# A change to a kernel

A Trainium2 kernel in Tile. Each change is traced through the code before it is run; then its result is given, and at the end why.

## The inputs

From the reference program:

~~~python
D_MODEL = 2048
BATCH = 1
SEQ = 256
DEPTH = 1
DEC_BATCH = 8
DEC_SEQ = 1
PAST_LEN = 2048
PAGE_SIZE = 128
POOL_WIDTH = D_MODEL // 4
POOL_WINDOWS = (2, 4, 8, 16)
POOL_GROUPS = len(POOL_WINDOWS)
POOL_GROUP_DIM = POOL_WIDTH // POOL_GROUPS
POOL_BUF = max(POOL_WINDOWS) - 1
LRU_WIDTH = D_MODEL // 2
LRU_BLOCKS = 8
LRU_BLOCK_DIM = LRU_WIDTH // LRU_BLOCKS
LRU_CONV = 4
LRU_C = 8.0
CONF_WIDTH = D_MODEL // 4
CONF_CONV = 31
D_FF = 4 * D_MODEL
N_BRANCH = 3
IN_COLS = POOL_WIDTH + 2 * LRU_WIDTH + 2 * CONF_WIDTH
EPS = 1e-6
kernel_name = "hybrid_pool_rglru_conformer_step"
~~~

The reference program's inputs, by name, type and shape:

~~~text
x_prompt: float32 [1, 256, 2048]
x_sample: float32 [8, 1, 2048]
state_pool: float32 [1, 8, 15, 512]
state_lru_conv: float32 [1, 8, 3, 1024]
state_lru_h: float32 [1, 8, 1024]
state_conf_conv: float32 [1, 8, 30, 512]
g_mix: float32 [1, 2048]
w_in: float32 [1, 2048, 3584]
w_pool_grp: float32 [1, 4, 128, 128]
pool_scale: float32 [1, 512]
w_pool_br: float32 [1, 512, 2048]
w_lru_conv: float32 [1, 4, 1024]
b_lru_conv: float32 [1, 1024]
w_lru_a: float32 [1, 8, 128, 128]
b_lru_a: float32 [1, 1024]
w_lru_x: float32 [1, 8, 128, 128]
b_lru_x: float32 [1, 1024]
lru_lambda: float32 [1, 1024]
w_lru_br: float32 [1, 1024, 2048]
w_conf_conv: float32 [1, 31, 512]
b_conf_conv: float32 [1, 512]
g_conf: float32 [1, 512]
b_conf: float32 [1, 512]
w_conf_br: float32 [1, 512, 2048]
w_gate: float32 [1, 2048, 6144]
b_gate: float32 [1, 6144]
w_out: float32 [1, 2048, 2048]
g_mlp: float32 [1, 2048]
w_up: float32 [1, 2048, 8192]
w_down: float32 [1, 8192, 2048]
g_final: float32 [2048]
~~~

## The kernel

This version passes the check below. Parts that the changes do not touch are left out, as marked.

~~~python
from contextlib import ExitStack
import numpy as np
import concourse.bass as bass
import concourse.tile as tile
from concourse import mybir
from concourse._compat import with_exitstack
F32 = mybir.dt.float32
F32R = mybir.dt.float32r
BF16 = mybir.dt.bfloat16
AF = mybir.ActivationFunctionType
ALU = mybir.AluOpType
AX = mybir.AxisListType
P = 128
D = 2048
TP = 256
TS = 8
N = TP + TS
KD = D // P
EPS = 1e-6
LN_EXP = "natural_log_exp_and_others"
ROOT = "abs_reciprocal_sqrt_and_small"
GELU_C = 1.5957691216057308
GELU_K = 0.044715
_PARAMS = [("pool_scale", 4), ("w_lru_conv", 32), ("b_lru_conv", 8), ("b_lru_a", 8),
           ("b_lru_x", 8), ("lru_lambda", 8), ("w_conf_conv", 124), ("b_conf_conv", 4), ("g_conf", 4),
           ("b_conf", 4), ("b_gate", 48), ("g_mlp", 16), ("g_final", 16), ("count", 16)]
PCOL, _at = {}, 0
for _n, _c in _PARAMS:
    PCOL[_n] = (_at, _at + _c)
    _at += _c
NPAR = _at
S_POOL, S_LC, S_CC, S_H = 0, 512, 768, 1760
S_IN = 1824
O_POOL, O_LC, O_CC, O_H = 1824, 1884, 1908, 2028
S_OUT = 2036
CH = 1024
NRAW = 6
NHI = 4
LRU_AT = ((4, 2), (4, 3), (4, 5), (4, 6))
WARM = 30
AHEAD = 3
EARLY = 2
WIDE = 4
ROW = N + CH
def weight_plan():
    groups = [("w_lru_in", 0, 2 * WIDE, 0)] + [("w_in", WIDE, KD - WIDE, m) for m in (1, 2)]
    groups += [("w_in", 0, 16, m) for m in (0, 3, 4, 6, 5)]
    for g in range(4):
        groups += [("w_gate", 0, 16, t) for t in ((0, 4, 1), (5,), (2, 6), (3, 7))[g]]
        groups += [("w_pool_br", 0, 4, g), ("w_lru_br", 0, 8, g)]
    groups += [("w_gate", 0, 16, 8 + g) for g in range(3)]
    groups += [("w_conf_br", 0, 4, 0), ("w_gate", 0, 16, 11)]
    groups += [("w_conf_br", 0, 4, g) for g in range(1, 4)]
    groups += [("w_out", 0, 16, m) for m in range(4)]
    for q in range(4):
        groups += [("w_up", 0, 16, q * 4 + m) for m in range(4)]
        groups += [("w_down", q * 16, 16, m) for m in range(4)]
    chunks = []
    for gi, (name, _, k, m) in enumerate(groups):
        for c in range(k // 2):
            chunks.append(("wide" if name == "w_lru_in" else "dense", gi, c, CH))
            if name == "w_in" and (m, c) in LRU_AT:
                chunks.append(("lru", LRU_AT.index((m, c)), 0, 512))
            if (name, m) == ("w_gate", 0) and c == 3:
                chunks += [("grp", 0, 0, 512), ("none", 0, 0, 0)]
    return groups, chunks
@with_exitstack
def hybrid_step(ctx: ExitStack, tc: tile.TileContext, head_in, x_in, par_in, st_in, wall, y_out, st_out):
    nc = tc.nc
    cpool = ctx.enter_context(tc.tile_pool(name="cpool", bufs=1))
    psum = ctx.enter_context(tc.tile_pool(name="psum", bufs=8, space=bass.MemoryType.PSUM))
    ctx.enter_context(tc.manual_schedule())
    def f(ap):
        return ap.bitcast(F32)
    raw = cpool.tile([P, NRAW, CH], F32, name="raw")
    whi = cpool.tile([P, NHI, CH], F32R, name="whi")
    wlo = cpool.tile([P, NHI, CH], F32R, name="wlo")
    qtmp = cpool.tile([P, 16 * N], F32, name="qtmp", tag="Q")
    first = cpool.tile([P, KD + EARLY * ROW], F32, name="first")
    early = first[:, KD:].rearrange("p (k c) -> p k c", k=EARLY)
    X = cpool.tile([P, KD, N], F32, name="X")
    A = cpool.tile([P, 32, N], F32R, name="A")
    B = [cpool.tile([P, 8, N], F32, name=f"tmp{i}", tag=f"B{i}") for i in range(4)]
    L = cpool.tile([P, 16, N], F32R, name="L", tag="L")
    G = cpool.tile([P, 24, N], F32, name="G")
    par = cpool.tile([P, NPAR], F32, name="par")
    st = cpool.tile([P, S_OUT], F32, name="st")
    rstd = cpool.tile([P, N], F32, name="rstd")
    ones = cpool.tile([P, P], F32, name="ones")
    ones_r = cpool.tile([P, P], F32R, name="ones_r")
    parts = cpool.tile([P, N], F32R, name="parts")
    fold = cpool.tile([P // 2, N], F32, name="fold")
    eps = cpool.tile([P, 1], F32, name="eps")
    sp = cpool.tile([P, 16], F32, name="sp")
    gfin = cpool.tile([P, KD], F32, name="gfin")
    def pv(name, i=None, n=1):
        a, b = PCOL[name]
        return par[:, a:b] if i is None else par[:, a + i:a + i + n]
    def acc():
        return psum.tile([P, 512], F32, name="acc", tag="acc")
    Gf = G.rearrange("p a n -> p (a n)")
    pext = qtmp[:, 2900:2900 + 4 * (15 + TP)].rearrange("p (g n) -> p g n", g=4)
    vext = B[3].rearrange("p a n -> p (a n)")[:, 8 * N - 4 * (30 + TP):].rearrange("p (g n) -> p g n", g=4)
    done = set()
    groups, chunks = weight_plan()
    n_pairs = len(chunks) // 2
    def dma_pair(p):
        s = (2 * p) % NRAW
        if p >= n_pairs:
            return
        if chunks[2 * p][3] == chunks[2 * p + 1][3] == CH:
            nc.sync.dma_start(raw[:, s:s + 2, :], wall[p].rearrange("p (a c) -> p a c", a=2))
        else:
            for h in range(2):
                if chunks[2 * p + h][3]:
                    dma_part(2 * p + h, 0, chunks[2 * p + h][3])
    def dma_part(c, a, b):
        nc.sync.dma_start(raw[:, c % NRAW, a:b], wall[c // 2, :, c % 2 * CH + a:c % 2 * CH + b])
    def dma_x(a, b):
        nc.sync.dma_start(X[:, a:b, :], x_in[:, a - EARLY:b - EARLY, :])
    def dma_first(a, b):
        nc.sync.dma_start(first[:, a:b], head_in[:, a:b])
    def x_tiles(a, b):
        return early[:, a:b, :N] if b <= EARLY else X[:, a:b, :]
    def split(j, a=0, b=CH):
        if j >= len(chunks) or not chunks[j][3]:
            return
        h, lo = whi[:, j % NHI, :], wlo[:, j % NHI, :]
        s = slice(a, min(b, chunks[j][3]))
        r = early[:, j, N + s.start:N + s.stop] if j < EARLY else raw[:, j % NRAW, s]
        nc.scalar.copy(h[:, s], r)
        nc.vector.tensor_tensor(lo[:, s], r, f(h[:, s]), op=ALU.subtract)
    def sent(x):
        return x.rearrange("p (t j) -> p j t", t=2)
    def halves(x):
        return x.rearrange("p (t j) -> p t j", t=2)
    def res(ps):
        return ps[:, :N].rearrange("p (j t) -> p t j", t=2)
    def spread(prompt, sample, ps, f):
        r, h = res(ps), N // 2
        for d, a, t in ((prompt[:, :h], r[:, 0, :], slice(0, h)), (prompt[:, h:], r[:, 1, :TP - h], slice(h, TP)),
                        (sample, r[:, 1, TP - h:], slice(TP, N))):
            nc.vector.tensor_tensor(d, a, f[:, t], op=ALU.mult)
    def mm3(ps, whi_t, wlo_t, xh, xl, first, last):
        xh, xl = sent(xh), sent(xl)
        nc.tensor.matmul(ps[:, :N], whi_t, xh, start=first, stop=False)
        nc.tensor.matmul(ps[:, :N], whi_t, xl, start=False, stop=False)
        nc.tensor.matmul(ps[:, :N], wlo_t, xh, start=False, stop=last)
    queues = {"lru": [], "pool": [], "conf": []}
    ready_at = dict.fromkeys(queues, 0)
# ... lines 151 to 153 left out
    delayed = []
    def stage(q, eng, cost, fns, gap=1):
        queues[q].append([eng, cost, list(fns), gap])
    def need(q, flag):
        queues[q].append(flag)
    def mark(q, flag):
        stage(q, "none", 0.0, [lambda: done.add(flag)], 0)
    def later(n, fn):
        delayed.append((now[0] + n, fn))
    def run_bg():
        if "lru" in done:
            income.update(act=1.3, dve=1.0)
        for item in [d for d in delayed if d[0] <= now[0]]:
            delayed.remove(item)
            item[1]()
        for e in credit:
            credit[e] = min(credit[e], 0.5 * income[e]) + income[e]
        for q, todo in queues.items():
            while todo and ready_at[q] <= now[0]:
                if isinstance(todo[0], str):
                    if todo[0] not in done:
                        break
                    todo.pop(0)
                    continue
                eng, cost, fns, gap = todo[0]
                if eng != "none" and credit[eng] < min(cost, income[eng]):
                    break
                fns.pop(0)()
                if eng != "none":
                    credit[eng] -= cost
                if not fns:
                    todo.pop(0)
                    ready_at[q] = now[0] + gap
    def spend(**kw):
        for e, c in kw.items():
            credit[e] -= c
    def root_seed(dst, ps, scale, load=True):
        if load:
            nc.scalar.preload_act_table_set(LN_EXP)
        nc.scalar.activation(dst, ps, AF.Ln, bias=eps, scale=scale)
        nc.scalar.activation(dst, dst, AF.Exp, scale=-0.5)
    def inverse_root(dst, ps, scale, t, load=True):
        root_seed(dst, ps, scale, load)
        nc.vector.tensor_tensor(t, dst, dst, op=ALU.mult)
        nc.vector.scalar_tensor_tensor(t, ps, EPS / scale, t, op0=ALU.add, op1=ALU.mult)
        nc.vector.tensor_scalar(t, t, -0.5 * scale, 1.5, op0=ALU.mult, op1=ALU.add)
        nc.vector.tensor_tensor(dst, dst, t, op=ALU.mult)
    UP, LOW = slice(0, P // 2), slice(P // 2, P)
    def sum_mm():
        ps = acc()
        nc.tensor.matmul(ps[:, :N], ones_r, parts, start=True, stop=True)
        return ps
    def rms_fold(total):
        nc.scalar.copy(fold, total[LOW])
        nc.vector.tensor_tensor(fold, total[UP], fold, op=ALU.add)
    def rms_rest():
        nc.vector.tensor_tensor(parts[LOW], fold, f(parts[UP]), op=ALU.subtract)
    def rms_parts(total):
        rms_fold(total)
        nc.scalar.copy(parts[UP], fold)
        rms_rest()
        spend(dve=0.8, act=0.8)
    def rms_close(load=True):
        ps = sum_mm()
        inverse_root(rstd, ps[:, :N], 1.0, G[:, 9, :], load)
        spend(dve=1.4, act=0.8)
    def split_scaled(hi, lo, x, g, dve=False):
        if dve:
            nc.vector.tensor_scalar(hi, x, g, None, op0=ALU.mult)
# ... lines 223 to 225 left out
    def split_plain(hi, lo, x):
        nc.scalar.copy(hi, x)
        nc.vector.tensor_tensor(lo, x, f(hi), op=ALU.subtract)
# ... lines 229 to 246 left out
    def x_tile(k):
        split_scaled(A[:, k, :], A[:, 16 + k, :], x_tiles(k, k + 1)[:, 0, :], first[:, k:k + 1], k < 1)
    def x_squares(j):
        t = sq4 if j == 0 else G[:, 4 * (j % 2):4 * (j % 2) + 4, :]
        for a, b in ((0, EARLY), (EARLY, 4)) if j == 0 else ((0, 4),):
            nc.scalar.activation(t[:, a:b, :], x_tiles(4 * j + a, 4 * j + b), AF.Square)
        spend(act=1.1)
        def add():
            nc.vector.tensor_tensor(sq4, sq4, t, op=ALU.add)
            spend(dve=1.25)
        if j:
            later(1, add)
    def x_sum():
        nc.vector.tensor_tensor(sq4[:, 0:2, :], sq4[:, 0:2, :], sq4[:, 2:4, :], op=ALU.add)
        nc.vector.tensor_tensor(sq4[:, 0, :], sq4[:, 0, :], sq4[:, 1, :], op=ALU.add)
        spend(dve=1.2)
    def x_rms():
        rms_close(False)
        later(0, lru_x_scale)
# ... lines 266 to 270 left out
        nc.scalar.activation(w, t0, AF.Exp, scale=-1.0)
# ... lines 272 to 274 left out
        eng = nc.gpsimd
        eng.tensor_tensor(t0, w, t1, op=ALU.mult)
        eng.tensor_tensor(t1, t0, t0, op=ALU.mult)
# ... lines 278 to 282 left out
        eng.tensor_tensor(t2, t2, t0, op=ALU.mult)
        eng.tensor_tensor(t2, t2, t4, op=ALU.add)
# ... lines 285 to 290 left out
    XC = G[:, 0:8, :]
    CT = G[:, 12:16, :]
    SG = G[:, 16:20, :]
    VC = G[:, 20:24, :]
    W = 15 + TP
    TM, GEL, RA, _ = B
    H = RA
    l_at = []
    def LH(s):
        if not l_at:
            l_at.append(cpool.tile([P, 16, N], F32R, name="LH", tag="L"))
        return l_at[0][:, s, :]
    def two(c):
        return slice(2 * c, 2 * c + 2)
    def lru_x_copy(ct, ps):
        nc.scalar.copy(halves(CT[:, ct, :]), res(ps))
        spend(act=0.42)
# ... lines 308 to 310 left out
        spend(dve=1.4)
        later(1, lambda: lru_conv(range(4)))
    def lru_x_evac(ct, ps):
        spread(el[:, ct, 3:], st_lc[:, ct, :, 3], ps, rstd)
        spend(dve=0.5)
    def lru_conv(cts):
        w0 = PCOL["w_lru_conv"][0]
        cs = slice(cts[0], cts[0] + len(cts))
        def first(ct):
            w = w0 + 4 * ct + 3
            nc.scalar.activation(XC[:, ct, :TP], el[:, ct, 3:], AF.Identity, bias=pv("b_lru_conv", ct),
                                 scale=par[:, w:w + 1])
        tap = (RA[:, cs, :TP], GEL[:, cs, :TP], SG[:, :, :TP])
        def product(ct, k):
            w = w0 + 4 * ct + k
            nc.scalar.activation(tap[k][:, ct - cts[0], :], el[:, ct, k:k + TP], AF.Copy, scale=par[:, w:w + 1])
        def gather(k):
            nc.vector.tensor_tensor(XC[:, cs, :TP], XC[:, cs, :TP], tap[k], op=ALU.add)
# ... lines 329 to 337 left out
        def products():
            wb = pv("w_lru_conv").rearrange("p (c k) -> p c k", c=8)[:, :, None, :].to_broadcast([P, 8, 8, 4])
            nc.gpsimd.tensor_tensor(tmp, st_lc, wb, op=ALU.mult)
            nc.gpsimd.tensor_copy(st[:, O_LC:O_LC + 24].rearrange("p (c k) -> p c k", c=8), el[:, :, TP:TP + 3])
        def sums():
            nc.vector.tensor_reduce(xs, tmp, op=ALU.add, axis=AX.X)
            nc.vector.tensor_tensor(xs, xs, pv("b_lru_conv")[:, :, None].to_broadcast([P, 8, 8]), op=ALU.add)
        stage("lru", "pool", 1.0, [products])
        stage("lru", "dve", 0.5, [sums])
    def stage_split(q, n, hi, lo, x, gap=1):
        stage(q, "act", 0.65, [lambda i=i: nc.scalar.copy(hi(i), x(i)) for i in range(n)])
        stage(q, "dve", 0.71, [lambda i=i: nc.vector.tensor_tensor(lo(i), x(i), f(hi(i)), op=ALU.subtract)
                               for i in range(n)], gap)
    def lo_two(t, at=8):
        return lambda c: t[:, at + 2 * c:at + 2 * c + 2, :]
    def hi_two(t):
        return lambda c: t[:, 2 * c:2 * c + 2, :]
# ... lines 355 to 365 left out
        spend(act=1.0)
        if ct % 2:
            def times():
                nc.vector.tensor_tensor(XC[:, ct - 1:ct + 1, :], XC[:, ct - 1:ct + 1, :], TM[:, ct - 1:ct + 1, :],
                                        op=ALU.mult)
                spend(dve=0.71)
            later(1, times)
    def lru_tail():
        S = []
        def scratch():
            S.append(cpool.tile([P, 16, N], F32, name="lscr", tag="L")[:, 0:8, :])
        def tanh(ct):
            nc.scalar.activation(TM[:, ct, :], RA[:, ct, :], AF.Tanh, scale=sp[:, ct:ct + 1])
        def decay(ct):
            nc.scalar.activation(RA[:, ct, :], RA[:, ct, :], AF.Exp, scale=sp[:, 8 + ct:9 + ct])
        def reset():
            nc.gpsimd.memset(TM[:, :, 0:1], 1.0)
            nc.gpsimd.memset(RA[:, :, 0:1], 0.0)
        def root(c):
            if not S:
                scratch()
            nc.scalar.activation(S[0][:, two(c), :], TM[:, two(c), :], AF.Sqrt)
        def wide(c, dst, x):
            nc.vector.scalar_tensor_tensor(dst[:, two(c), :], RA[:, two(c), :], 1.0, x[:, two(c), :],
                                           op0=ALU.add, op1=ALU.mult)
        def a_of(c):
            nc.vector.tensor_scalar(TM[:, two(c), :], TM[:, two(c), :], -1.0, 1.0, op0=ALU.mult, op1=ALU.add)
        def times(c):
            nc.vector.tensor_tensor(RA[:, two(c), :], RA[:, two(c), :], XC[:, two(c), :], op=ALU.mult)
        def scan(ct):
            nc.vector.tensor_tensor_scan(H[:, ct, :TP], TM[:, ct, :TP], RA[:, ct, :TP], 0.0,
                                         op0=ALU.mult, op1=ALU.add)
# ... lines 398 to 415 left out
    def gel_evac(ct, ps):
        assert "conv" in done
        nc.vector.tensor_tensor(halves(GEL[:, ct, :]), res(ps), halves(rstd), op=ALU.mult)
        spend(dve=0.4)
    def gelu(c0):
        cs = (c0, c0 + 1)
        def times(c, dst, t):
            nc.vector.tensor_tensor(dst[:, two(c), :], dst[:, two(c), :], t[:, two(c), :], op=ALU.mult)
        def act(c, src, func, **kw):
            nc.scalar.activation(TM[:, two(c), :], src[:, two(c), :], func, **kw)
# ... lines 426 to 431 left out
    def cb_evac(ct, ps):
        nc.vector.tensor_tensor(halves(SG[:, ct, :]), res(ps), halves(rstd), op=ALU.mult)
        spend(dve=0.43)
        if ct == 3:
            later(1, lambda: nc.scalar.activation(SG, SG, AF.Sigmoid))
            later(2, scaled)
    def scaled():
        nc.vector.tensor_tensor(SG, SG, rstd[:, None, :].to_broadcast([P, 4, N]), op=ALU.mult)
        spend(dve=1.25)
    def ca_evac(ct, ps):
        spread(vext[:, ct, 30:], st_cc[:, ct, :, 30], ps, SG[:, ct, :])
        spend(dve=0.5)
    def conf():
        wc = PCOL["w_conf_conv"][0]
        g4 = range(4)
        def start(ct):
            nc.scalar.activation(VC[:, ct, :TP], vext[:, ct, 30:], AF.Identity, bias=pv("b_conf_conv", ct),
                                 scale=par[:, wc + 31 * ct + 30:wc + 31 * ct + 31])
        def product(ct, k, dst):
            w = wc + 31 * ct + k
            nc.scalar.activation(dst[:, ct, :TP], vext[:, ct, k:k + TP], AF.Copy, scale=par[:, w:w + 1])
        def gather(src):
            nc.vector.tensor_tensor(VC[:, :, :TP], VC[:, :, :TP], src[:, :, :TP], op=ALU.add)
        tmp = CT.rearrange("p c n -> p (c n)")[:, :992].rearrange("p (c b k) -> p c b k", c=4, b=8)
        vs = VC[:, :, TP:N]
        def products():
            wb = pv("w_conf_conv").rearrange("p (c k) -> p c k", c=4)[:, :, None, :].to_broadcast([P, 4, 8, 31])
            nc.gpsimd.tensor_tensor(tmp, st_cc, wb, op=ALU.mult)
            nc.gpsimd.tensor_copy(st[:, O_CC:O_CC + 120].rearrange("p (c k) -> p c k", c=4), vext[:, :, TP:TP + 30])
        def sums():
            nc.vector.tensor_reduce(vs, tmp, op=ALU.add, axis=AX.X)
            nc.vector.tensor_tensor(vs, vs, pv("b_conf_conv")[:, :, None].to_broadcast([P, 4, 8]), op=ALU.add)
        def total(src):
            nc.gpsimd.tensor_tensor(CT[:, 0:2, :], src[:, 0:2, :], src[:, 2:4, :], op=ALU.add)
            nc.gpsimd.tensor_tensor(CT[:, 0, :], CT[:, 0, :], CT[:, 1, :], op=ALU.add)
        kept = []
        def ones_mm():
            kept.append(sum_mm())
        def cut(gap):
            stage(q, "act", 0.4, [lambda: rms_fold(CT[:, 0, :])], 0)
            stage(q, "act", 0.4, [lambda: nc.scalar.copy(parts[UP], fold)], 0)
            stage(q, "dve", 0.8, [rms_rest], gap)
        def wide(i):
            return CT[:, i, None, :].to_broadcast([P, 2, N])
        def act(ct):
            nc.scalar.activation(SG[:, ct, :], VC[:, ct, :], AF.Sigmoid, bias=pv("b_conf", ct), scale=pv("g_conf", ct))
        def affine(ct):
            nc.vector.tensor_scalar(VC[:, ct, :], VC[:, ct, :], pv("g_conf", ct), pv("b_conf", ct),
                                    op0=ALU.mult, op1=ALU.add)
        def mul(ct):
            nc.gpsimd.tensor_tensor(VC[:, ct, :], VC[:, ct, :], SG[:, ct, :], op=ALU.mult)
# ... lines 483 to 513 left out
    def pool_evac(gi, ps):
        spread(pext[:, gi, 15:], st_po[:, gi, :, 15], ps, rstd)
        spend(dve=0.5)
    Sa = qtmp[:, 0:4 * W].rearrange("p (g n) -> p g n", g=4)
    Sb = qtmp[:, 4 * W:7 * W].rearrange("p (g n) -> p g n", g=3)
    DU = G[:, 8:12, :]
    q_at = []
    def Q(s):
        if not q_at:
            q_at.append(cpool.tile([P, 16, N], F32R, name="Q", tag="Q"))
        return q_at[0][:, s, :]
    def pooling():
        def part(i, g0):
            return (pext, Sa, Sb, Sa, Sb)[i][:, g0 - (i in (2, 4)):, :]
# ... lines 528 to 532 left out
        def rows():
            nc.gpsimd.tensor_copy(st[:, O_POOL:O_POOL + 60].rearrange("p (c k) -> p c k", c=4),
                                  pext[:, :, TP:TP + 15])
        def diff(gi):
# ... lines 537 to 540 left out
            nc.vector.scalar_tensor_tensor(d[:, 16:TP], s[:, 16:], 1.0 / w, u[:, 16:], op0=ALU.mult, op1=ALU.subtract)
            nc.vector.scalar_tensor_tensor(s[:, :16], pv("count"), 1.0 / w, s[:, :16], op0=ALU.max, op1=ALU.mult)
            nc.vector.tensor_tensor(d[:, :16], s[:, :16], u[:, :16], op=ALU.subtract)
            us = st_po[:, gi, :, 15]
# ... lines 545 to 548 left out
        stage("pool", "dve", 0.8, [lambda gi=gi: diff(gi) for gi in range(4)])
        stage_split("pool", 2, lambda c: Q(slice(2 * c, 2 * c + 2)), lambda c: Q(slice(8 + 2 * c, 10 + 2 * c)), lambda c: DU[:, 2 * c:2 * c + 2, :])
        mark("pool", "pool")
    def grp_mm(c):
        assert "pool" in done
        hi, lo = whi[:, c % NHI, :], wlo[:, c % NHI, :]
        for gi in range(4):
            s = slice(gi * P, (gi + 1) * P)
            ps = acc()
            mm3(ps, hi[:, s], lo[:, s], Q(gi), Q(8 + gi), True, True)
            nc.scalar.activation(halves(DU[:, gi, :]), res(ps), AF.Copy, scale=pv("pool_scale", gi))
        stage_split("pool", 2, lambda c: Q(slice(2 * c, 2 * c + 2)), lambda c: Q(slice(8 + 2 * c, 10 + 2 * c)), lambda c: DU[:, 2 * c:2 * c + 2, :])
        mark("pool", "grp")
    M = []
    def bpart(k):
        if not M:
            M.extend(cpool.tile([P, 8, N], F32R, name=f"xn2{i}", tag=f"B{i}") for i in range(4))
        return M[k // 8][:, k % 8, :], M[2 + k // 8][:, k % 8, :]
    def gate_tile(br, g, m):
        if br == 2:
            return G[:, 4 * g + m, :]
        if br and g % 2:
            return GEL[:, m, :]
        return G[:, g % 2 * 8 + br * 4 + m, :]
    def partial(k):
        return (TM if k < 8 else RA)[:, k % 8, :]
    def gate_evac(br, g, m, ps):
        assert {"b_term", "grp"} <= done and (br != 1 or g % 2 == 0 or "lru" in done) and ("conf" in done or br < 2 or g < 3)
        t = gate_tile(br, g, m)
        nc.vector.tensor_tensor(halves(t), res(ps), halves(rstd), op=ALU.mult)
        def rest():
            nc.scalar.activation(t, t, AF.Sigmoid, bias=pv("b_gate", br * 16 + g * 4 + m))
            spend(act=0.5)
        spend(dve=0.43)
        later(1 + m // 2, rest)
    def branch_evac(br, g, m, ps):
        assert "grp" in done and (br < 1 or "lru" in done) and (br < 2 or "conf" in done)
        t = gate_tile(br, g, m)
        k = g * 4 + m
        nc.vector.tensor_tensor(halves(t), res(ps), halves(t), op=ALU.mult)
        spend(dve=0.43)
        if br == 1:
            nc.gpsimd.tensor_tensor(partial(k), t, gate_tile(0, g, m), op=ALU.add)
            spend(pool=0.8)
        if br == 2:
            nc.gpsimd.tensor_tensor(t, t, partial(k), op=ALU.add)
            spend(pool=0.8)
            later_split(A[:, k, :], A[:, 16 + k, :], t, 1 if g else 2 + m // 2)
    def later_split(hi, lo, x, n):
        def one():
            nc.scalar.copy(hi, x)
            spend(act=0.4)
        def other():
            nc.vector.tensor_tensor(lo, x, f(hi), op=ALU.subtract)
            spend(dve=0.35)
        later(n, one)
        later(n + 1, other)
    sq2 = G[:, 20, :]
    def out_evac(m, ps):
        nc.vector.tensor_tensor(halves(X[:, m, :]), halves(x_tiles(m, m + 1)[:, 0, :]), res(ps), op=ALU.add)
        spend(dve=0.4)
        hi, lo = bpart(m)
        def one():
            nc.scalar.activation(hi, X[:, m, :], AF.Copy, scale=pv("g_mlp", m))
            square_add(m)
            spend(act=0.8)
        def other():
            nc.vector.scalar_tensor_tensor(lo, X[:, m, :], pv("g_mlp", m), f(hi),
                                           op0=ALU.mult, op1=ALU.subtract)
            spend(dve=0.35)
        later(m % 4 // 2, one)
        later(m % 4 // 2 + 1, other)
        if m == KD - 1:
            later(3, lambda: rms_parts(sq2))
            later(4, rms_close)
    def square_add(m, add=True):
        t = sq2 if m == 0 else G[:, 21 + m % 3, :]
        nc.scalar.activation(t, X[:, m, :], AF.Square)
        if m and add:
            nc.gpsimd.tensor_tensor(sq2, sq2, t, op=ALU.add)
    def hid(q, k):
        if q % 2 == 0:
            return A[:, k, :], A[:, 16 + k, :]
        return LH(k), Q(k)
    def up_evac(q, m, ps):
        hi, lo = hid(q, m)
        t = G[:, m % 8, :]
        nc.vector.scalar_tensor_tensor(halves(t), res(ps), 0.0, halves(rstd), op0=ALU.max, op1=ALU.mult)
        spend(dve=0.4)
        def one():
            nc.scalar.activation(t, t, AF.Square)
            nc.scalar.copy(hi, t)
            spend(act=0.8)
        def other():
            nc.vector.tensor_tensor(lo, t, f(hi), op=ALU.subtract)
            spend(dve=0.35)
        later(1 + m % 4 // 2, one)
        later(2 + m % 4 // 2, other)
    def half(h):
        return slice(h * (N // 2), (h + 1) * (N // 2))
    def down_evac(q, m, ps):
        if (q, m) == (3, KD - 1):
            for h in range(2):
                nc.vector.tensor_tensor(X[:, m, half(h)], X[:, m, half(h)], res(ps)[:, h, :], op=ALU.add)
                nc.vector.tensor_tensor(G[:, 11, half(h)], X[:, m, half(h)], X[:, m, half(h)], op=ALU.mult)
            return
        nc.vector.tensor_tensor(halves(X[:, m, :]), halves(X[:, m, :]), res(ps), op=ALU.add)
        spend(dve=0.4)
        if q == 3:
            def rest():
                square_add(m, m < KD - 2)
                nc.scalar.activation(X[:, m, :], X[:, m, :], AF.Copy, scale=gfin[:, m:m + 1])
            later(0 if m >= KD - 4 else 1 + m % 4 // 2, rest)
    def group(gi):
        name, k0, _, m = groups[gi]
        if name == "w_in":
            def rhs(i):
                return A[:, i, :], A[:, 16 + i, :]
            fn = {0: pool_evac, 1: lru_x_copy, 2: lambda c, p: lru_x_evac(4 + c, p), 3: gel_evac,
                  4: lambda c, p: gel_evac(4 + c, p), 5: ca_evac, 6: cb_evac}[m]
            return rhs, fn
        if name == "w_gate":
            return (lambda i: (A[:, i, :], A[:, 16 + i, :])), (lambda c, p: gate_evac(m // 4, m % 4, c, p))
        if name == "w_pool_br":
            assert "grp" in done
            return (lambda i: (Q(i), Q(8 + i))), (lambda c, p: branch_evac(0, m, c, p))
        if name == "w_lru_br":
            assert "lru" in done
            return (lambda i: (LH(i), LH(8 + i))), (lambda c, p: branch_evac(1, m, c, p))
        if name == "w_conf_br":
            assert "conf" in done
            return (lambda i: (Q(4 + i), Q(12 + i))), (lambda c, p: branch_evac(2, m, c, p))
        if name == "w_out":
            return (lambda i: (A[:, i, :], A[:, 16 + i, :])), (lambda c, p: out_evac(m * 4 + c, p))
        if name == "w_up":
            return bpart, (lambda c, p: up_evac(m // 4, (m % 4) * 4 + c, p))
        q = k0 // 16
        return (lambda i: hid(q, i)), (lambda c, p: down_evac(q, m * 4 + c, p))
    def after(gi):
        name, _, _, m = groups[gi]
        if name == "w_in":
            if m == 2:
# ... lines 691 to 694 left out
                mark("lru", "xc")
            elif m == 5:
                conf()
            elif m == 0:
                pooling()
            elif m in (3, 4):
                if m == 4:
                    gelu(0)
                    gelu(2)
                    stage_split("lru", 4, lambda c: LH(two(c)), lambda c: LH(slice(8 + 2 * c, 10 + 2 * c)),
                                lambda c: GEL[:, two(c), :])
                    mark("lru", "lru")
    def wide_mm(k):
        hi, lo = whi[:, k % NHI, :], wlo[:, k % NHI, :]
        for ms in ((0, 1), (2, 3), (4, 5), (6, 7)) if k == 0 else (range(4), range(4, 8)):
            for w, x, start in ((hi, k, True), (hi, KD + k, False), (lo, k, False)):
                for m in ms:
                    nc.tensor.matmul(pair[m][:, :N], w[:, m * P:(m + 1) * P], sent(A[:, x, :]),
                                     start=start and k == 0, stop=False)
    def x_of(i):
        return [i] if i < WIDE else range(2 * i - WIDE, min(2 * i - WIDE + 2, KD))
    def tile_mm(i, gi, c, kt, m, rhs, pss, stop):
        s = slice(kt * 512 + m * P, kt * 512 + (m + 1) * P)
        xh, xl = rhs(2 * c + kt + (WIDE if gi < 3 else 0))
        mm3(pss[m], whi[:, i % NHI, s], wlo[:, i % NHI, s], xh, xl, c == 0 and kt == 0 and gi > 2, stop)
    x_tile(0)
    for a in range(0, CH, 256):
        split(0, a, a + 256)
    for c in (1, 2):
        x_tile(c)
        split(c, 0, 512)
        split(c, 512, CH)
    pair = [acc() for _ in range(8)]
    pss = None
    for i, ch in enumerate(chunks):
        now[0] = i
        for k in x_of(i + AHEAD):
            x_tile(k)
        for a in (0, 512) if i < 3 else (0,):
            split(i + AHEAD, a, a + (512 if i < 3 else CH))
        if ch[0] == "wide":
            wide_mm(i)
        if i == 16:
            softplus()
            nc.vector.tensor_scalar(gfin, pv("g_final"), -0.5, None, op0=ALU.mult)
        if i == 0:
            dma_x(12, 16)
        if i % 2 == 0:
            dma_pair((i + 8) // 2)
        if i == 3:
            nc.sync.dma_start(par, par_in)
            nc.sync.dma_start(st[:, :S_IN], st_in)
        kind, gi, c, _ = ch
        if kind == "dense":
            rhs, fn = group(gi)
            n = groups[gi][2] // 2
            if c == 0:
                pss = [acc() for _ in range(4)] if gi > 2 else pair[4 * gi - 4:4 * gi]
            if i < len(chunks) - 2:
                for kt in range(2):
                    if i == 13 and kt == 1:
                        x_rms()
                    for m in range(4):
                        tile_mm(i, gi, c, kt, m, rhs, pss, c == n - 1 and kt == 1)
            elif i == len(chunks) - 1:
                for m in range(4):
                    for b in range(4):
                        tile_mm(i - 1 + b // 2, gi, c - 1 + b // 2, b % 2, m, rhs, pss, b == 3)
            if c == n - 1:
                for m in range(4):
                    fn(m, pss[m])
                after(gi)
        elif kind == "lru":
            for j in range(2):
                lru_gate_mm(2 * gi + j, i, j)
            if gi == 3:
                lru_tail()
        elif kind == "grp":
            grp_mm(i)
        if i == len(chunks) - 4:
            nc.scalar.preload_act_table_set(ROOT)
        if i == 140:
            nc.sync.dma_start(st_out, st)
        if 5 <= i < 9:
            x_squares(i - 5)
        if i == 9:
            later(0, x_sum)
            later(1, lambda: rms_parts(sq4[:, 0, :]))
        run_bg()
    while delayed:
        now[0] += 1
        run_bg()
    assert not any(queues.values())
    ps = [acc(), acc()]
    for k, t in enumerate((20, 21 + (KD - 2) % 3, 11)):
        for h in range(2):
            nc.tensor.matmul(ps[h][:, half(h)], ones, G[:, t, half(h)], start=k == 0, stop=k == 2)
    Y = raw.rearrange("p a c -> p (a c)")[:, :KD * N].rearrange("p (h k n) -> p h k n", h=2, k=KD)
    t, last = G[:, 9, :], acc()
    factor = G[:, 10, :]
    for h in range(2):
        nc.scalar.activation(rstd[:, half(h)], ps[h][:, half(h)], AF.Abs_reciprocal_sqrt, bias=eps)
    nc.scalar.activation(X[:, KD - 1, :], X[:, KD - 1, :], AF.Copy, scale=gfin[:, KD - 1:KD])
    def root(h):
        c, n = half(h), N // 2
        nc.vector.scalar_tensor_tensor(t[:, c], ps[h][:, c], EPS, rstd[:, c], op0=ALU.add, op1=ALU.mult)
        nc.vector.tensor_tensor(t[:, c], t[:, c], rstd[:, c], op=ALU.mult)
        nc.vector.scalar_tensor_tensor(last[:, c], t[:, c], -3.0, rstd[:, c], op0=ALU.add, op1=ALU.mult)
        nc.gpsimd.tensor_scalar(factor[:, c], t[:, c], 1.0, -3.0, op0=ALU.mult, op1=ALU.add)
        nc.gpsimd.tensor_tensor(factor[:, c], factor[:, c], rstd[:, c], op=ALU.mult)
    def scaled(eng, queue, h, a, b, by):
        k = slice(a, b)
        eng.tensor_tensor(Y[:, h, k, :], X[:, k, half(h)], by[:, None, half(h)].to_broadcast([P, b - a, N // 2]),
                          op=ALU.mult)
        queue.dma_start(y_out[:, h, k, :], Y[:, h, k, :])
    def own(h, a, b):
        scaled(nc.gpsimd, nc.scalar, h, a, b, factor)
    def wide(h, a, b):
        scaled(nc.vector, nc.sync, h, a, b, last)
    root(0)
    wide(0, 0, 3)
    own(0, 12, 16)
    wide(0, 3, 6)
    wide(0, 6, 9)
    wide(0, 9, 12)
    root(1)
    wide(1, 0, 4)
    own(1, 13, 16)
    wide(1, 4, 8)
    wide(1, 8, 13)
def _vec(a):
    return a.reshape(-1, P).T
def _taps(a):
    k, c = a.shape
    return a.reshape(k, c // P, P).transpose(2, 1, 0).reshape(P, -1)
def _rows(a, pad):
    b, r, c = a.shape
    out = np.zeros((P, c // P, b, r + pad), a.dtype)
    out[..., :r] = a.reshape(b, r, c // P, P).transpose(3, 2, 0, 1)
    return out.reshape(P, -1)
def _stream(w):
    groups, chunks = weight_plan()
    out = np.zeros((len(chunks) // 2, P, 2, CH), w["w_in"].dtype)
    blocks = np.stack([w["w_lru_a"], w["w_lru_x"]], 1)
    for i, (kind, gi, c, n) in enumerate(chunks):
        if kind == "wide":
            a = w["w_in"][c * P:(c + 1) * P, 512:512 + CH][None]
        elif kind == "dense":
            name, k0, _, m = groups[gi]
            a = w[name][(k0 + 2 * c) * P:(k0 + 2 * c + 2) * P, m * 512:(m + 1) * 512].reshape(2, P, 512)
        elif kind == "lru":
            a = blocks[2 * gi:2 * gi + 2].reshape(4, P, P)
        elif kind == "grp":
            a = w["w_pool_grp"]
        else:
            continue
        out[i // 2, :, i % 2, :n] = a.transpose(1, 0, 2).reshape(P, n)
    return out.reshape(-1, P, 2 * CH)
def kernel(**inputs):
    import concourse.bacc as _bacc
    from concourse.bass_utils import run_bass_kernel_spmd as _run
    a = {n: np.asarray(v) for n, v in inputs.items()}
    tok = np.concatenate([a["x_prompt"][0], a["x_sample"][:, 0]], 0)
    x = np.concatenate([_vec(a["g_mix"][0]), tok.reshape(N, KD, P).transpose(2, 1, 0).reshape(P, KD * N)], 1)
    count = np.array([1.0 / (t + 1) for t in range(16)], np.float32)
    par = []
    for n, _ in _PARAMS:
        if n == "count":
            par.append(np.broadcast_to(count, (P, 16)))
        elif n in ("w_lru_conv", "w_conf_conv"):
            par.append(_taps(a[n][0]))
        else:
            par.append(_vec(a[n].reshape(-1)))
    par = np.ascontiguousarray(np.concatenate(par, 1))
    st = np.ascontiguousarray(np.concatenate([
        _rows(a["state_pool"][0], 1), _rows(a["state_lru_conv"][0], 1), _rows(a["state_conf_conv"][0], 1),
        _rows(a["state_lru_h"][0][:, None, :], 0)], 1))
    vec = x[:, :KD]
    x = np.ascontiguousarray(x[:, KD:].reshape(P, KD, N))
    wall = _stream({n: a[n][0] for n in ("w_in", "w_pool_grp", "w_pool_br", "w_lru_a", "w_lru_x", "w_lru_br",
                                         "w_conf_br", "w_gate", "w_out", "w_up", "w_down")})
    nc = _bacc.Bacc("TRN2", target_bir_lowering=False, num_devices=1,
                    dynamic_dma_scratch_size=1024)
    head = np.concatenate([vec] + [t for k in range(EARLY) for t in (x[:, k], a["w_in"][0][k * P:(k + 1) * P, 512:512 + CH])], 1)
    arrays = {"head_dram": np.ascontiguousarray(head), "x_dram": np.ascontiguousarray(x[:, EARLY:]), "par_dram": par, "st_dram": st, "wall_dram": wall}
    args = [nc.dram_tensor(n, v.shape, mybir.dt.from_np(v.dtype), kind="ExternalInput").ap()
            for n, v in arrays.items()]
    args.append(nc.dram_tensor("y_dram", (P, 2, KD, N // 2), F32, kind="ExternalOutput").ap())
    args.append(nc.dram_tensor("so_dram", (P, S_OUT), F32, kind="ExternalOutput").ap())
    with tile.TileContext(nc) as tc:
        hybrid_step(tc, *args)
    r = _run(nc, [arrays], core_ids=[0])
    y, so = r.results[0]["y_dram"], r.results[0]["so_dram"]
    y = y.reshape(P, 2, KD, N // 2).transpose(1, 3, 2, 0).reshape(N, D)
    yp = np.ascontiguousarray(y[:TP])[None]
    ys = np.ascontiguousarray(y[TP:])[:, None]
    def rows_s(at, c, k):
        v = so[:, at:at + c * TS * k].reshape(P, c, TS, k)[..., 1:]
        return np.ascontiguousarray(v.transpose(2, 3, 1, 0).reshape(1, TS, k - 1, c * P))
    def rows_p(at, c, k):
        v = so[:, at:at + c * k].reshape(P, c, k)
        return np.ascontiguousarray(v.transpose(2, 1, 0).reshape(1, 1, k, c * P))
    h_s = np.ascontiguousarray(so[:, S_H:S_H + 64].reshape(P, 8, TS).transpose(2, 1, 0).reshape(1, TS, 1024))
    h_p = np.ascontiguousarray(so[:, O_H:O_H + 8].T.reshape(1, 1, 1024))
    return (yp, ys, rows_p(O_POOL, 4, 15), rows_p(O_LC, 8, 3), h_p, rows_p(O_CC, 4, 30),
            rows_s(S_POOL, 4, 16), rows_s(S_LC, 8, 4), h_s, rows_s(S_CC, 4, 31))
~~~

## The check

Each version is built for the chip and then run in the instruction-level simulator with its race detector on. The run must end, and the outputs must be finite and agree with the reference within bounds. A version can fail by a data race, a semaphore race, a deadlock, NaN or inf, wrong values, a read of memory that it has not written, or a refusal by the build. The simulator fills memory that was never written with NaN and refuses most reads of bytes that still belong to an earlier tile. Tile gives a tile its slot at its first write; tiles of one tag take their slots in the order in which the code first writes them, while other ready work may be reordered; a deadlock over slots is found when the kernel is built.

## Change 1, to the kernel above

~~~diff
--- before.py
+++ after.py
@@ -17,13 +17,14 @@
 N = TP + TS
 KD = D // P
 EPS = 1e-6
+KA = 12
 LN_EXP = "natural_log_exp_and_others"
 ROOT = "abs_reciprocal_sqrt_and_small"
 GELU_C = 1.5957691216057308
 GELU_K = 0.044715
 _PARAMS = [("pool_scale", 4), ("w_lru_conv", 32), ("b_lru_conv", 8), ("b_lru_a", 8),
            ("b_lru_x", 8), ("lru_lambda", 8), ("w_conf_conv", 124), ("b_conf_conv", 4), ("g_conf", 4),
-           ("b_conf", 4), ("b_gate", 48), ("g_mlp", 16), ("g_final", 16), ("count", 16)]
+           ("b_conf", 4), ("b_gate", 48), ("g_mlp", 16), ("g_final", KA), ("count", 16)]
 PCOL, _at = {}, 0
 for _n, _c in _PARAMS:
     PCOL[_n] = (_at, _at + _c)
@@ -40,7 +41,12 @@
 WARM = 30
 AHEAD = 3
 EARLY = 2
+SINGLE = 4
 WIDE = 4
+TAIL = 4
+KF = 64
+CUT = (0, 128, 224, N)
+PAD = 288
 ROW = N + CH
 def weight_plan():
     groups = [("w_lru_in", 0, 2 * WIDE, 0)] + [("w_in", WIDE, KD - WIDE, m) for m in (1, 2)]
@@ -54,7 +60,8 @@
     groups += [("w_out", 0, 16, m) for m in range(4)]
     for q in range(4):
         groups += [("w_up", 0, 16, q * 4 + m) for m in range(4)]
-        groups += [("w_down", q * 16, 16, m) for m in range(4)]
+        groups += [("w_down", q * 16, 16, m) for m in range(4)] if q < 3 else (
+            [("w_down", 48, 16 - TAIL, 3)] + [("w_down", 48, 16, m) for m in range(3)] + [("w_down", KF - TAIL, TAIL, 3)])
     chunks = []
     for gi, (name, _, k, m) in enumerate(groups):
         for c in range(k // 2):
@@ -65,7 +72,7 @@
                 chunks += [("grp", 0, 0, 512), ("none", 0, 0, 0)]
     return groups, chunks
 @with_exitstack
-def hybrid_step(ctx: ExitStack, tc: tile.TileContext, head_in, x_in, par_in, st_in, wall, y_out, st_out):
+def hybrid_step(ctx: ExitStack, tc: tile.TileContext, head_in, x_in, par_in, st_in, row_in, wall, y_out, t_out, st_out):
     nc = tc.nc
     cpool = ctx.enter_context(tc.tile_pool(name="cpool", bufs=1))
     psum = ctx.enter_context(tc.tile_pool(name="psum", bufs=8, space=bass.MemoryType.PSUM))
@@ -92,7 +99,7 @@
     fold = cpool.tile([P // 2, N], F32, name="fold")
     eps = cpool.tile([P, 1], F32, name="eps")
     sp = cpool.tile([P, 16], F32, name="sp")
-    gfin = cpool.tile([P, KD], F32, name="gfin")
+    gfin = cpool.tile([P, KA], F32, name="gfin")
     def pv(name, i=None, n=1):
         a, b = PCOL[name]
         return par[:, a:b] if i is None else par[:, a + i:a + i + n]
@@ -108,7 +115,7 @@
         s = (2 * p) % NRAW
         if p >= n_pairs:
             return
-        if chunks[2 * p][3] == chunks[2 * p + 1][3] == CH:
+        if chunks[2 * p][3] == chunks[2 * p + 1][3] == CH and p < n_pairs - SINGLE:
             nc.sync.dma_start(raw[:, s:s + 2, :], wall[p].rearrange("p (a c) -> p a c", a=2))
         else:
             for h in range(2):
@@ -625,7 +632,8 @@
         t = sq2 if m == 0 else G[:, 21 + m % 3, :]
         nc.scalar.activation(t, X[:, m, :], AF.Square)
         if m and add:
-            nc.gpsimd.tensor_tensor(sq2, sq2, t, op=ALU.add)
+            for h in range(2):
+                nc.gpsimd.tensor_tensor(sq2[:, half(h)], sq2[:, half(h)], t[:, half(h)], op=ALU.add)
     def hid(q, k):
         if q % 2 == 0:
             return A[:, k, :], A[:, 16 + k, :]
@@ -647,18 +655,44 @@
     def half(h):
         return slice(h * (N // 2), (h + 1) * (N // 2))
     def down_evac(q, m, ps):
-        if (q, m) == (3, KD - 1):
-            for h in range(2):
-                nc.vector.tensor_tensor(X[:, m, half(h)], X[:, m, half(h)], res(ps)[:, h, :], op=ALU.add)
-                nc.vector.tensor_tensor(G[:, 11, half(h)], X[:, m, half(h)], X[:, m, half(h)], op=ALU.mult)
+        if q == 3 and m >= KA:
+            nc.vector.tensor_tensor(halves(T["held"][:, m - KA, :N]), halves(X[:, m, :]), res(ps), op=ALU.add)
+            spend(dve=0.4)
+            later(1 + (m - KA) // 2, lambda: turn(m - KA))
             return
         nc.vector.tensor_tensor(halves(X[:, m, :]), halves(X[:, m, :]), res(ps), op=ALU.add)
         spend(dve=0.4)
         if q == 3:
             def rest():
-                square_add(m, m < KD - 2)
+                square_add(m)
                 nc.scalar.activation(X[:, m, :], X[:, m, :], AF.Copy, scale=gfin[:, m:m + 1])
-            later(0 if m >= KD - 4 else 1 + m % 4 // 2, rest)
+            later(0 if m >= KA - 4 else 1 + m % 4 // 2, rest)
+    def turn(i):
+        nc.vector.transpose(T["turned"][:, i, :], T["held"][:, i, :])
+        spend(dve=0.35)
+    def dma_turned(n):
+        j, q = n // 4, n % 4
+        g = 2 if j > 6 else j // 4
+        a = 32 * j - CUT[g]
+        r = min(32, N - 32 * j)
+        nc.sync.dma_start(T["resid"][a:a + r, g, :].rearrange("t (m q f) -> t m q f", m=4, q=4)[:, :, q, :],
+                          T["turned"][32 * q:32 * q + r, :, 32 * j:32 * j + 32])
+    T = {}
+    def end_tiles():
+        e = [cpool.tile([P, 8, N], F32, name=f"end{i}", tag=f"B{i}").rearrange("p a n -> p (a n)") for i in range(4)]
+        T["held"] = e[0][:, :4 * PAD].rearrange("p (m n) -> p m n", m=4)
+        T["turned"] = e[1][:, :4 * PAD].rearrange("p (m n) -> p m n", m=4)
+        T["resid"], T["sum"] = (t[:, :3 * 512].rearrange("p (g n) -> p g n", g=3) for t in e[2:])
+        T["unit"], T["eye"] = (e[0][:, 4 * PAD + i * P:4 * PAD + (i + 1) * P] for i in range(2))
+        T["g"] = e[0][:, 4 * PAD + 2 * P:4 * PAD + 2 * P + 512]
+        T["stat"] = e[1][:, 4 * PAD:4 * PAD + 24].rearrange("p (k g) -> p k g", g=3)
+        T["copy"] = e[1][:, 4 * PAD + 24:4 * PAD + 24 + N]
+        nc.gpsimd.memset(T["held"][:, :, N:], 0.0)
+        nc.gpsimd.memset(T["unit"], 1.0)
+        nc.gpsimd.affine_select(out=T["eye"], in_=T["unit"], pattern=[[1, P]], compare_op=ALU.is_equal, fill=0.0,
+                                base=0, channel_multiplier=-1)
+        nc.sync.dma_start(T["g"], row_in)
+        later(2, lambda: nc.scalar.activation(T["g"], T["g"], AF.Copy, scale=-0.5))
     def group(gi):
         name, k0, _, m = groups[gi]
         if name == "w_in":
@@ -748,15 +782,20 @@
         if kind == "dense":
             rhs, fn = group(gi)
             n = groups[gi][2] // 2
+            if i >= len(chunks) - 2:
+                run_bg()
+                continue
             if c == 0:
                 pss = [acc() for _ in range(4)] if gi > 2 else pair[4 * gi - 4:4 * gi]
-            if i < len(chunks) - 2:
+                if groups[gi][:2] == ("w_down", 48) and groups[gi][3] == 3:
+                    end_tiles()
+            if i < len(chunks) - 4:
                 for kt in range(2):
                     if i == 13 and kt == 1:
                         x_rms()
                     for m in range(4):
                         tile_mm(i, gi, c, kt, m, rhs, pss, c == n - 1 and kt == 1)
-            elif i == len(chunks) - 1:
+            elif i == len(chunks) - 3:
                 for m in range(4):
                     for b in range(4):
                         tile_mm(i - 1 + b // 2, gi, c - 1 + b // 2, b % 2, m, rhs, pss, b == 3)
@@ -775,6 +814,9 @@
             nc.scalar.preload_act_table_set(ROOT)
         if i == 140:
             nc.sync.dma_start(st_out, st)
+        if len(chunks) - 25 <= i < len(chunks) - 7:
+            for n in range(2):
+                dma_turned(2 * (i - len(chunks) + 25) + n)
         if 5 <= i < 9:
             x_squares(i - 5)
         if i == 9:
@@ -785,43 +827,117 @@
         now[0] += 1
         run_bg()
     assert not any(queues.values())
-    ps = [acc(), acc()]
-    for k, t in enumerate((20, 21 + (KD - 2) % 3, 11)):
-        for h in range(2):
-            nc.tensor.matmul(ps[h][:, half(h)], ones, G[:, t, half(h)], start=k == 0, stop=k == 2)
-    Y = raw.rearrange("p a c -> p (a c)")[:, :KD * N].rearrange("p (h k n) -> p h k n", h=2, k=KD)
-    t, last = G[:, 9, :], acc()
-    factor = G[:, 10, :]
-    for h in range(2):
-        nc.scalar.activation(rstd[:, half(h)], ps[h][:, half(h)], AF.Abs_reciprocal_sqrt, bias=eps)
-    nc.scalar.activation(X[:, KD - 1, :], X[:, KD - 1, :], AF.Copy, scale=gfin[:, KD - 1:KD])
-    def root(h):
-        c, n = half(h), N // 2
-        nc.vector.scalar_tensor_tensor(t[:, c], ps[h][:, c], EPS, rstd[:, c], op0=ALU.add, op1=ALU.mult)
-        nc.vector.tensor_tensor(t[:, c], t[:, c], rstd[:, c], op=ALU.mult)
-        nc.vector.scalar_tensor_tensor(last[:, c], t[:, c], -3.0, rstd[:, c], op0=ALU.add, op1=ALU.mult)
-        nc.gpsimd.tensor_scalar(factor[:, c], t[:, c], 1.0, -3.0, op0=ALU.mult, op1=ALU.add)
-        nc.gpsimd.tensor_tensor(factor[:, c], factor[:, c], rstd[:, c], op=ALU.mult)
-    def scaled(eng, queue, h, a, b, by):
-        k = slice(a, b)
-        eng.tensor_tensor(Y[:, h, k, :], X[:, k, half(h)], by[:, None, half(h)].to_broadcast([P, b - a, N // 2]),
-                          op=ALU.mult)
-        queue.dma_start(y_out[:, h, k, :], Y[:, h, k, :])
-    def own(h, a, b):
-        scaled(nc.gpsimd, nc.scalar, h, a, b, factor)
-    def wide(h, a, b):
-        scaled(nc.vector, nc.sync, h, a, b, last)
+    nL = len(chunks)
+    V, U = T["sum"], first[:, :3 * 512].rearrange("p (g n) -> p g n", g=3)
+    Y = raw.rearrange("p a c -> p (a c)")
+    stat, inv, fb, diag = T["stat"], acc(), [], []
+    size = [b - a for a, b in zip(CUT, CUT[1:])]
+    def toks(g):
+        return slice(CUT[g], CUT[g + 1])
+    def token_mm(g, ps, a, b, steps):
+        for s in steps:
+            kt, way = divmod(s, 3)
+            slot, at = (nL - 2 + kt // 2) % NHI, kt % 2 * 512
+            w = (wlo if way == 2 else whi)[:, slot, at + a:at + b]
+            x = hid(3, KD - TAIL + kt)[way == 1]
+            nc.tensor.matmul(ps[:size[g], :b - a], x[:, toks(g)], sent(w), start=s == 0, stop=s == 3 * TAIL - 1)
+    def others():
+        for g in range(3):
+            nc.tensor.matmul(inv[:size[g], g:g + 1], sq2[:, toks(g)], ones[:, 0:1], start=True, stop=True)
+    def spread_mm(g):
+        fb.append(acc())
+        nc.tensor.matmul(fb[g][:, :size[g]], T["unit"][:size[g], :], diag[g], start=True, stop=True)
+    def st_col(k, g):
+        return stat[:size[g], k, g:g + 1]
+    def other_in(g):
+        nc.vector.tensor_scalar(st_col(0, g), inv[:size[g], g:g + 1], EPS, None, op0=ALU.add)
+    def token_sum(g, ps, a, b):
+        n = size[g]
+        nc.vector.tensor_tensor(halves(V[:n, g, a:b]), halves(T["resid"][:n, g, a:b]),
+                                ps[:n, :b - a].rearrange("p (j t) -> p t j", t=2), op=ALU.add)
+    def token_square(g, a, b, k):
+        nc.scalar.activation(Gf[:size[g], a:b], V[:size[g], g, a:b], AF.Square, accum_out=st_col(k, g))
+    def weighed(g, a, b):
+        n = size[g]
+        nc.gpsimd.tensor_tensor(U[:n, g, a:b], V[:n, g, a:b], T["g"][:n, a:b], op=ALU.mult)
+    def seed(g, k, more):
+        nc.scalar.activation(st_col(3, g), st_col(k, g), AF.Abs_reciprocal_sqrt, bias=st_col(more, g), scale=1.0 / D)
+    def mean(g, k, more, to):
+        nc.vector.tensor_scalar(st_col(to, g), st_col(k, g), 1.0 / D, st_col(more, g), op0=ALU.mult, op1=ALU.add)
+    def root(g):
+        n, y = size[g], st_col(3, g)
+        nc.vector.scalar_tensor_tensor(st_col(5, g), st_col(4, g), y, y, op0=ALU.mult, op1=ALU.mult)
+        nc.vector.scalar_tensor_tensor(st_col(6, g), st_col(5, g), -3.0, y, op0=ALU.add, op1=ALU.mult)
+        diag.append(Gf[:n, 4 * N + P * g:4 * N + P * g + n])
+        nc.vector.tensor_scalar(diag[g], T["eye"][:n, :n], st_col(6, g), None, op0=ALU.mult)
+    def token_out(g):
+        n = size[g]
+        y = Y[:n, KA * N + 512 * g:KA * N + 512 * (g + 1)]
+        nc.scalar.activation(y, U[:n, g, :], AF.Copy, scale=st_col(6, g))
+        nc.scalar.dma_start(t_out[toks(g), :], y)
+    def factor_copy(g):
+        nc.scalar.copy(T["copy"][:, toks(g)], fb[g][:, :size[g]])
+    def piece(g, a, b, own=False):
+        n = size[g]
+        at = KA * CUT[g]
+        y = Y[:, at + a * n:at + b * n]
+        by = T["copy"][:, toks(g)] if own else fb[g][:, :n]
+        (nc.gpsimd if own else nc.vector).tensor_tensor(
+            y.rearrange("p (k n) -> p k n", n=n), X[:, a:b, toks(g)],
+            by[:, None, :].to_broadcast([P, b - a, n]), op=ALU.mult)
+        nc.sync.dma_start(y_out[:, at + a * n:at + b * n], y)
+    every = range(3 * TAIL)
+    pa, pb = acc(), acc()
+    token_mm(0, pa, 0, 512, every)
+    token_sum(0, pa, 0, 512)
+    token_square(0, 0, 512, 1)
+    weighed(0, 0, 512)
+    token_mm(1, pb, 0, 512, every[:2])
+    others()
+    token_mm(1, pb, 0, 512, every[2:9])
+    for g in range(3):
+        other_in(g)
+    seed(0, 1, 0)
+    mean(0, 1, 0, 4)
     root(0)
-    wide(0, 0, 3)
-    own(0, 12, 16)
-    wide(0, 3, 6)
-    wide(0, 6, 9)
-    wide(0, 9, 12)
+    spread_mm(0)
+    token_mm(1, pb, 0, 512, every[9:])
+    token_out(0)
+    factor_copy(0)
+    piece(0, 0, 3)
+    piece(0, 8, 12, True)
+    token_sum(1, pb, 0, 512)
+    token_square(1, 0, 512, 1)
+    weighed(1, 0, 512)
+    piece(0, 3, 6)
+    piece(0, 6, 8)
+    pc = [acc(), acc()]
+    token_mm(2, pc[0], 0, 256, every)
+    seed(1, 1, 0)
+    mean(1, 1, 0, 4)
     root(1)
-    wide(1, 0, 4)
-    own(1, 13, 16)
-    wide(1, 4, 8)
-    wide(1, 8, 13)
+    token_out(1)
+    token_sum(2, pc[0], 0, 256)
+    token_square(2, 0, 256, 1)
+    weighed(2, 0, 256)
+    mean(2, 1, 0, 2)
+    token_mm(2, pc[1], 256, 512, every[:6])
+    spread_mm(1)
+    token_mm(2, pc[1], 256, 512, every[6:])
+    factor_copy(1)
+    piece(1, 0, 4)
+    token_sum(2, pc[1], 256, 512)
+    token_square(2, 256, 512, 7)
+    piece(1, 8, 12, True)
+    weighed(2, 256, 512)
+    piece(1, 4, 8)
+    seed(2, 7, 2)
+    mean(2, 7, 2, 4)
+    root(2)
+    spread_mm(2)
+    token_out(2)
+    piece(2, 0, 6)
+    piece(2, 6, 12)
 def _vec(a):
     return a.reshape(-1, P).T
 def _taps(a):
@@ -863,6 +979,8 @@
             par.append(np.broadcast_to(count, (P, 16)))
         elif n in ("w_lru_conv", "w_conf_conv"):
             par.append(_taps(a[n][0]))
+        elif n == "g_final":
+            par.append(_vec(a[n][:KA * P]))
         else:
             par.append(_vec(a[n].reshape(-1)))
     par = np.ascontiguousarray(np.concatenate(par, 1))
@@ -876,16 +994,20 @@
     nc = _bacc.Bacc("TRN2", target_bir_lowering=False, num_devices=1,
                     dynamic_dma_scratch_size=1024)
     head = np.concatenate([vec] + [t for k in range(EARLY) for t in (x[:, k], a["w_in"][0][k * P:(k + 1) * P, 512:512 + CH])], 1)
-    arrays = {"head_dram": np.ascontiguousarray(head), "x_dram": np.ascontiguousarray(x[:, EARLY:]), "par_dram": par, "st_dram": st, "wall_dram": wall}
+    arrays = {"head_dram": np.ascontiguousarray(head), "x_dram": np.ascontiguousarray(x[:, EARLY:]), "par_dram": par, "st_dram": st,
+              "row_dram": np.ascontiguousarray(np.broadcast_to(a["g_final"][None, KA * P:], (P, D - KA * P))), "wall_dram": wall}
     args = [nc.dram_tensor(n, v.shape, mybir.dt.from_np(v.dtype), kind="ExternalInput").ap()
             for n, v in arrays.items()]
-    args.append(nc.dram_tensor("y_dram", (P, 2, KD, N // 2), F32, kind="ExternalOutput").ap())
+    args.append(nc.dram_tensor("y_dram", (P, KA * N), F32, kind="ExternalOutput").ap())
+    args.append(nc.dram_tensor("t_dram", (N, D - KA * P), F32, kind="ExternalOutput").ap())
     args.append(nc.dram_tensor("so_dram", (P, S_OUT), F32, kind="ExternalOutput").ap())
     with tile.TileContext(nc) as tc:
         hybrid_step(tc, *args)
     r = _run(nc, [arrays], core_ids=[0])
     y, so = r.results[0]["y_dram"], r.results[0]["so_dram"]
-    y = y.reshape(P, 2, KD, N // 2).transpose(1, 3, 2, 0).reshape(N, D)
+    y = np.concatenate([y[:, KA * u:KA * v].reshape(P, KA, v - u).transpose(2, 1, 0).reshape(v - u, KA * P)
+                        for u, v in zip(CUT, CUT[1:])], 0)
+    y = np.concatenate([y, r.results[0]["t_dram"]], 1)
     yp = np.ascontiguousarray(y[:TP])[None]
     ys = np.ascontiguousarray(y[TP:])[:, None]
     def rows_s(at, c, k):
~~~

### Trace

1. The diff in order.
 - Constants: `KA = 12`, `SINGLE`, `TAIL = 4`, `KF = 64`, `CUT = (0,128,224,264)`, `PAD = 288`; `g_final` and `gfin` shrink to 12 columns.
 - `weight_plan`: the last w_down becomes m=3 with 12 k-tiles, then m=0..2 with 16, then m=3 with the last 4.
 - `dma_pair`: the last four pairs go as single halves into `raw`.
 - `square_add`: the add is cut in halves.
 - `down_evac`: tiles m>=12 of q=3 go to `T["held"]`, then `turn` transposes into `T["turned"]`, and `dma_turned` moves that to `T["resid"]`.
 - `end_tiles`: four new tiles on tags B0..B3.
 - Main loop: the last two chunks run only `run_bg`; `end_tiles` is called; `dma_turned` is issued for 18 trips.
 - Tail: token-major matmuls, `inv`, `fb`, `pa`, `pb`, `pc` on tag acc; outputs `y_out` and `t_out`.
 - Host: `row_dram`, a new y layout and a concatenation.

2. Chunk numbering. The old q=3 w_down gave 4*8 = 32 chunks; the new one gives 6 + 24 + 2 = 32, so the total keeps its parity. With nL chunks, the short m=3 group is nL-32..nL-27, m=0 is nL-26..nL-19, m=1 is nL-18..nL-11, m=2 is nL-10..nL-3, and the last group is nL-2 and nL-1. Host `_stream` uses `k0 + 2 * c`, so rows start at tile 48 and at tile 60, which matches `hid(3, 0..11)` and `hid(3, 12..15)`.

3. Are the weight slots alive for the tail? `split(i + AHEAD)` at nL-4 fills chunk nL-1, and later calls return at `j >= len(chunks)`. With NHI = 4 the four last chunks hold four different slots. At nL-3 the combined loop reads chunks nL-4 and nL-3. `token_mm` reads `(nL - 2 + kt // 2) % NHI`, the other two. Nothing overwrites them, so this is in order.

4. Is any accumulation group left open? At nL-4 nothing is multiplied, and at nL-3 `b` runs 0..3 with `stop` at 3. The start flag is `c == 0 and kt == 0`, issued at nL-10. The short group stops at c == 5, kt == 1. The groups are whole.

5. Space in the new tiles: each has 8*264 = 2112 columns. e[0] uses 1152 + 256 + 512 = 1920; e[1] uses 1152 + 24 + 264 = 1440; e[2] and e[3] use 1536. They have the size of the earlier B tiles, so no pool growth follows. The previous holders, the `xn2` tiles, are last read by w_up of q=3, which ends at nL-33, before `end_tiles` at nL-32.

6. Who writes what in the new tiles? `held` columns N..288 are memset in `end_tiles`, and `held[:, m - KA, :N]` is written in `down_evac`. `unit`, `eye` and `g` are written in `end_tiles`. `turned` is written only by `turn(i)`, one slice `[:, i, :]` at a time. The question is whether all four slices are written before the first `dma_turned`.

7. Timing of `turn`. The short group has n = 12 // 2 = 6, so `c == n - 1` holds at i = nL-27, and `fn(m, pss[m])` is called with `now[0]` = nL-27. `later(1 + (m - KA) // 2, lambda: turn(m - KA))` gives due times nL-26 for slices 0 and 1, and nL-25 for slices 2 and 3. `run_bg` runs an item when `d[0] <= now[0]`, so slices 0 and 1 are transposed in the `run_bg` of trip nL-26, and slices 2 and 3 in that of trip nL-25.

8. Timing of the first read. `if len(chunks) - 25 <= i < len(chunks) - 7` first holds at i = nL-25, with n = 0 and 1. In the loop body this stands before `run_bg()`, which is the last statement. Hence in trip nL-25 `dma_turned(0)` and `dma_turned(1)` are written before `turn(2)` and `turn(3)`.

9. What do those two DMAs read? For n = 0: j = 0, q = 0, g = 0, a = 0, r = 32, with source `T["turned"][32 * q:32 * q + r, :, 32 * j:32 * j + 32]`, that is partitions 0..31, all four m, columns 0..31. For n = 1 it is partitions 32..63. The middle index is a full slice, so slices 2 and 3 are included, at columns 576..607 and 864..895 of e[1]. No earlier line writes them; e[1] has so far received only columns 0..575, from `turn(0)` and `turn(1)`.

10. Could something reorder the later transposes in front? Dependencies follow the order of the code: the DMA reads, then `turn(2)` writes the same bytes, so an ordering can only hold the write behind the read. Could another `run_bg` call have run the items earlier? Its other loop call is at i >= nL-2, and the last is after the loop. The left-out bodies of `after` and `add` do not move this: `after` for w_down comes after `fn` in trip nL-27, and the due times come from `later`, which is printed. The bytes therefore still carry what the B1 slot held before, the `xn21` data, under a tile that has not written them.

11. The remaining trips of `dma_turned`: n = 2..35 come from nL-24 on, after all four turns. The last, n = 35, has j = 8, g = 2, a = 32, r = 8, and stays within 40 rows. The feature index m*128 + q*32 + f agrees with the 32x32 block transpose. Only n = 0 and n = 1 are early, giving residual rows of tokens 0..31 for half of their features.

12. The tail. The acc tiles are `pa`, `pb`, `inv`, `fb[0]`, `pc[0]`, `pc[1]`, `fb[1]`, `fb[2]`: eight for eight slots, with the loop's banks all evacuated beforehand. `others` starts three times in one bank; the Trainium skill's PSUM page says that a first matmul clears written bits and not data, so earlier columns of `inv` survive. `token_mm` column order j,t is undone in `token_sum`. GpSimd operands in `weighed` and in `piece(..., True)` are SBUF, since `T["copy"]` is used there. `st_col(6, g)` is written in `root` before `diag` and `token_out` read it. The factor -3 + s·y² meets the -0.5 of `T["g"]` and `gfin`, so the sign comes out right.

13. Weighing. Slot order, weights, PSUM and layouts close. The early DMA pair of steps 8 and 9 is met on every schedule, because it is fixed by the order in which the code is written. The forecast is a refused read of unwritten tile bytes in `turned` when the first `dma_turned` runs. Should the stale bytes be let through, wrong values would follow, but the check states that such a read is refused.

Verdict before the run: it reads memory that it has not written, or goes out of bounds (chance of passing: 4 in 100).

### Result

The version read memory that it had not written, or went out of bounds.

~~~text
RuntimeError: Attempt to read data for sbuf tensor end1_13333 (id: 37) accessed memory that's potentially conflicting with
  - xn21_6228 (line 572, id: 33)
~~~

## Trying a fix

Steps 8 and 9 found this fault: the refused `end1` read is `dma_turned(0)` in trip nL-25, ahead of `turn(2)` and `turn(3)`. Line 572 and id 33 belong to `xn21`, the earlier B1 tile; id 37 is `end1`. The transfer window must open one trip later.

~~~diff
--- before.py
+++ after.py
@@ -815,7 +815,7 @@
         if i == 140:
             nc.sync.dma_start(st_out, st)
-        if len(chunks) - 25 <= i < len(chunks) - 7:
+        if len(chunks) - 24 <= i < len(chunks) - 6:
             for n in range(2):
-                dma_turned(2 * (i - len(chunks) + 25) + n)
+                dma_turned(2 * (i - len(chunks) + 24) + n)
         if 5 <= i < 9:
             x_squares(i - 5)
~~~

All four transposes are now written by the end of trip nL-25, before the first transfer at nL-24. The 18 trips still cover n = 0 to 35 and end at nL-7, ahead of the tail's reads of `resid`. Space and slots are unchanged. What remains is a fault in the tail that the refusal hid, such as the three starts in the bank of `inv`; the recount finds none, so a pass is likely. Chance of passing: 85 in 100.

The patched version passed the check.

The run confirms that one trip's delay is enough; it does not test the tail on a chip, since the patched version was not run on one. The patch cures the fault and keeps all 36 transfers, each pair one trip later. "The transfer window must open one trip later" is too strong: booking all four turns with `later(1, ...)` would put them in nL-26. The message names no DMA: the pass shows that the early pair held the refused read, and that it was `dma_turned(0)` is inferred from the order of the code.

## Why change 1 failed

The rule is program order: Tile derives its dependencies from the order in which the code writes the accesses, so a write coded after a read can only be held behind it. In the code the first two `dma_turned` calls stand before `turn(2)` and `turn(3)`, and the check's refusal of bytes of an earlier tile makes that visible. Before the change each DMA to `y_out` followed its own `eng.tensor_tensor` after `while delayed:`. The DMA to `st_out` at trip 140 already read deferred writes, such as those to `st` in the two `products` functions, so it rests on the same rule. A chip would be harmed too: by the code, 64 stale features per DMA, 128 of 512, reach `resid` for tokens 0..31 (not run on a chip).

The trace in hindsight. The forecast was right. Steps 7 to 9 decided it. Recounting confirms the chunk ranges (6 + 24 + 2 = 32), column offsets 576 and 864, 18 trips giving n = 0..35, and the last call's a = 32, r = 8. Step 10 rests on the printed `later` calls, so nothing was guessed. Step 11's half is what the two DMAs carry, 256 of 512 features; of these 128 are stale. The patched version's pass settles, for the simulator only, the doubts closed in steps 3 to 5 and 12. No second fault showed.

To carry over. When a change places a read, by a DMA or by an engine, at a fixed trip while the writes that it reads are deferred through `later` or a queue, compare the due trip of the last write with the first read, and note whether the read stands before `run_bg()` in that trip.
